# A change to a kernel

A Trainium2 kernel in raw Bass. Each change is traced through the code before it is run; then its result is given, and at the end why.

## The inputs

From the reference program:

~~~python
D_MODEL = 2048
BATCH = 1
SEQ = 256
DEPTH = 2
MIX_WIDTH = D_MODEL
HEAD_DIM = 128
ATTN_WIDTH = MIX_WIDTH // 2
N_HEADS = ATTN_WIDTH // HEAD_DIM
POOL_WIDTH = MIX_WIDTH - ATTN_WIDTH
POOL_WINDOWS = (2, 4, 8, 16)
N_POOL_GROUPS = len(POOL_WINDOWS)
POOL_GROUP = POOL_WIDTH // N_POOL_GROUPS
IN_WIDTH = 3 * ATTN_WIDTH + POOL_WIDTH
DILATED_CONFIGS = ((128, 1), (512, 4), (2048, 16))
Q_BLOCK = 64
ROPE_DIM = HEAD_DIM // 4
ROPE_THETA = 500000.0
D_FF = 4 * D_MODEL
EPS = 1e-6
NEG_BIG = -1e30
kernel_name = "hybrid_dilated_attn_multiscale_pool_encoder"
_drawn_inputs = setup_inputs
def setup_inputs(seed: int = 0) -> dict:
    key = jax.random.key(seed)
    ks = jax.random.split(key, 16)
    f32 = jnp.float32
    def gain(k, n):
        return 1.0 + 0.05 * jax.random.normal(k, (DEPTH, n), f32)
    x = jax.random.normal(ks[0], (BATCH, SEQ, D_MODEL), f32)
    positions = jnp.broadcast_to(jnp.arange(SEQ, dtype=jnp.int32), (BATCH, SEQ))
    return {
        "x": x,
        "positions": positions,
        "g_mix_pre": gain(ks[1], D_MODEL),
        "w_in": jax.random.normal(ks[2], (DEPTH, D_MODEL, IN_WIDTH), f32) * D_MODEL ** -0.5,
        "g_attn_out": gain(ks[3], ATTN_WIDTH),
        "w_pool": jax.random.normal(ks[4], (DEPTH, N_POOL_GROUPS, POOL_GROUP, POOL_GROUP), f32) * POOL_GROUP ** -0.5,
        "pool_scale": 1.0 + 0.1 * jax.random.normal(ks[5], (DEPTH, POOL_WIDTH), f32),
        "g_pool_out": gain(ks[6], POOL_WIDTH),
        "w_out": jax.random.normal(ks[7], (DEPTH, MIX_WIDTH, D_MODEL), f32) * MIX_WIDTH ** -0.5,
        "g_mix_post": gain(ks[8], D_MODEL),
        "g_ffn_pre": gain(ks[9], D_MODEL),
        "w_up": jax.random.normal(ks[10], (DEPTH, D_MODEL, D_FF), f32) * D_MODEL ** -0.5,
        "w_down": jax.random.normal(ks[11], (DEPTH, D_FF, D_MODEL), f32) * D_FF ** -0.5,
        "g_ffn_post": gain(ks[12], D_MODEL),
    }
def setup_inputs(seed=0):
    import zlib
    import numpy as np
    out = dict(_drawn_inputs(seed))
    spreads = {}
    factors = {}
    for name, (base, spread) in spreads.items():
        noise = np.random.default_rng([zlib.crc32(name.encode()), seed]).standard_normal(out[name].shape)
        drawn = base * np.exp(spread * noise) if base else spread * noise
        out[name] = __import__('jax').numpy.asarray(drawn.astype(out[name].dtype))
    for name, factor in factors.items():
        out[name] = (out[name] * factor).astype(out[name].dtype)
    return out
~~~

## The kernel

This version passes the check below. Parts that the changes do not touch are left out, as marked.

~~~python
import numpy as np
import concourse.bass as bass
from concourse import mybir
F32 = mybir.dt.float32
F32R = mybir.dt.float32r
I32 = mybir.dt.int32
ALU = mybir.AluOpType
ACT = mybir.ActivationFunctionType
AX = mybir.AxisListType
P = 128
D = 2048
SEQ = 256
DEPTH = 2
T = SEQ // P
HALF_W = D // 2
HEADS = HALF_W // 128
WINDOWS = (2, 4, 8, 16)
GROUP = HALF_W // len(WINDOWS)
D_FF = 4 * D
# ... lines 20 to 23 left out
CH = 512
KT = D // P
PAIRS = 4
FF_GROUPS = D_FF // D
UNITS_A = 8
CHUNKS = D // CH
# ... lines 30 to 36 left out
ACC_F = ACC_B2 + CHUNKS
ACC_LAYER = ACC_F + FF_GROUPS * 2 * CHUNKS
TB_Y = 4
TB_QK = 6
# ... lines 41 to 50 stand in the diff
SQ_F = 26
SQ_LAYER = 34
RS_X1, RS_P, RS_A, RS_POST1, RS_X2, RS_POST2 = 0, 2, 3, 4, 6, 8
RS_LAYER = 10
COL_X1, COL_P, COL_A, COL_POST1, COL_X2, COL_POST2 = 0, 2, 4, 6, 8, 10
G_MIX, G_FFN, G_ATTN, G_POOL, G_LAYER = 0, 16, 32, 40, 48
# ... lines 57 to 65 left out
XG_SLOTS = 2
# ... lines 67 to 70 left out
def build(nc, x_in, positions, g_mix_pre, w_in, g_attn_out, w_pool, pool_scale, g_pool_out,
          w_out, g_mix_post, g_ffn_pre, w_up, w_down, g_ffn_post, out):
# ... lines 73 to 78 left out
    def at(name, shape, dtype, offset):
        return nc.alloc_sbuf_tensor_at(name, shape, dtype, offset=offset)
    def own(name, shape, dtype=F32):
        return at(name, shape, dtype, region(4 * int(np.prod(shape[1:]))))
    x = own("x", [P, T, D])
    raw = own("raw", [P, RAW, 2 * CH])
# ... lines 85 to 87 left out
    h_hi = at("h_hi", [P, KT, SEQ], F32R, r_h)
    h_lo = at("h_lo", [P, KT, SEQ], F32R, r_h + 4 * KT * SEQ)
# ... lines 90 to 100 left out
    acc = at("acc", [P, T, D], F32, r_acc)
# ... lines 102 to 115 left out
    ident = own("ident", [P, P])
    bias = own("bias", [P, T, SEQ])
    band = own("band", [P, len(WINDOWS), T, BAND])
    rows_mix = at("rows_mix", [2 * KT, P], F32, r_f)
    rows_others = at("rows_others", [4 * KT, P], F32, r_f + 4 * P)
    gains_d = own("gains_d", [P, 2, DEPTH + 1, KT])
    gains_half = own("gains_half", [P, 2, DEPTH + 1, KT // 2])
    gain = own("gain", [P, G_LAYER])
    cos_t = own("cos_t", [P, T, ROPE // 2])
    sin_t = own("sin_t", [P, T, ROPE // 2])
    pos_i = own("pos_i", [P, T], I32)
# ... lines 127 to 141 left out
    acc_bank = [nc.alloc_psum_tensor(f"acc_bank{t}", [P, CH], F32) for t in range(T)]
    t_bank = [nc.alloc_psum_tensor(f"t_bank{n}", [P, CH], F32) for n in range(2)]
    s_bank = [nc.alloc_psum_tensor(f"s_bank{n}", [P, CH], F32) for n in range(2)]
    o_bank = nc.alloc_psum_tensor("o_bank", [P, CH], F32)
    ssa_bank = nc.alloc_psum_tensor("ssa_bank", [P, CH], F32)
    sem = nc.alloc_semaphore
    gains_loaded, others_loaded, pos_loaded = (sem("gains_loaded"), sem("others_loaded"),
                                               sem("pos_loaded"))
    ones_made, warm_done = sem("ones_made"), sem("warm_done")
    x_loaded = [sem(f"x_loaded{n}") for n in range(3)]
    raw_loaded = [sem(f"raw_loaded{p}") for p in range(RAW)]
    pool_w_loaded, scale_loaded = sem("pool_w_loaded"), sem("scale_loaded")
    post_row_loaded = sem("post_row_loaded")
    stored = sem("stored")
    hi_made, lo_made, w_used = sem("hi_made"), sem("lo_made"), sem("w_used")
    acc_done = sem("acc_done")
    acc_free = [sem(f"acc_free{t}") for t in range(T)]
    tb_done = [sem(f"tb_done{n}") for n in range(2)]
# ... lines 160 to 165 stand in the diff
    setup_done, gains_turned, gains_ready, gain_ready = (sem("setup_done"), sem("gains_turned"),
                                                         sem("gains_ready"), sem("gain_ready"))
    ident_made, table_step, band_ready, bias_ready = (sem("ident_made"), sem("table_step"),
                                                      sem("band_ready"), sem("bias_ready"))
    angle_ready, rope_table_ready = sem("angle_ready"), sem("rope_table_ready")
    pooled_done, pooled_ready, y_done, y_ready = (sem("pooled_done"), sem("pooled_ready"),
                                                  sem("y_done"), sem("y_ready"))
    rope_step = sem("rope_step")
    s_done, score_ready, max_ready = sem("s_done"), sem("score_ready"), sem("max_ready")
    exp_done, rden_ready, prob_ready = sem("exp_done"), sem("rden_ready"), sem("prob_ready")
    o_done, o_squared, o_summed = sem("o_done"), sem("o_squared"), sem("o_summed")
    ssa_done = sem("ssa_done")
    def h_cols(t):
        return slice(t * P, (t + 1) * P)
    def c_cols(c):
        return slice(c * CH, (c + 1) * CH)
# ... lines 182 to 187 stand in the diff
        else:
            eng.wait_ge(w_used, RING + PAIRS * hu + PAIRS)
# ... lines 190 to 197 stand in the diff
                for p in range(PAIRS):
                    sp.wait_ge(lo_made, hu * PAIRS + p + 1)
                    src = w[ld(l, 1), ld(row + p * 2 * P, 2 * P), ld(col, CH)]
                    sp.dma_start(raw[:, p, :].rearrange("p (k c) -> p k c", k=2),
                                 src.rearrange("a (k p) c -> p (a k) c", p=P)
                                 ).then_inc(raw_loaded[p], 16)
            def load_unit(w, l, row, col, hu):
                load_half(w, l, row, col, hu)
                load_half(w, l, row + HALF_W, col, hu + 1)
            def load_post_row(g, l):
                src = g[ld(l, 1), :].to_broadcast([P, D])
                sp.dma_start(post_row[:, :], src).then_inc(post_row_loaded, 16)
            def load_group(l, g):
                hu = l * HU_LAYER + HU_F + g * HU_GROUP
                with sp.Fori(0, CHUNKS) as u:
# ... lines 213 to 222 stand in the diff
                             ).then_inc(pool_w_loaded, 16)
                sp.dma_start(scale_row[:, :], pool_scale[ld(l, 1), :].to_broadcast([P, HALF_W])
                             ).then_inc(scale_loaded, 16)
                with sp.Fori(0, 6) as u:
                    load_unit(w_in, l, 0, u * CH, hu + 4 + u * 2)
                sp.wait_ge(post_ready, T_INIT + l * 4 * CHUNKS)
                load_post_row(g_mix_post, l)
                with sp.Fori(0, CHUNKS) as c:
                    load_half(w_out, l, HALF_W, c * CH, hu + HU_B1 + c)
                with sp.Fori(0, CHUNKS) as c:
                    load_half(w_out, l, 0, c * CH, hu + HU_B2 + c)
                with sp.Fori(0, FF_GROUPS - 1) as g:
                    load_group(l, g)
                sp.wait_ge(post_ready, T_INIT + l * 4 * CHUNKS + 2 * CHUNKS)
# ... lines 237 to 239 left out
            for t in range(T):
                for c in range(CHUNKS):
                    sp.wait_ge(x_ready, 16 * DEPTH + t * CHUNKS + c + 1)
                    sp.dma_start(out_rows[t][:, c_cols(c)], x[:, t, c_cols(c)]).then_inc(stored, 16)
            sp.wait_ge(stored, 16 * T * CHUNKS)
        @block.tensor
        def _(pe):
            def pair(t, p, hu, half, hi, lo, k0, bank, first, last, result):
# ... lines 248 to 253 left out
                for k in range(2):
                    kt = k0 + 2 * p + k
                    xh, xl = hi[:, kt, h_cols(t)], lo[:, kt, h_cols(t)]
                    wh = w_hi[:, slot, c_cols(k)]
                    wl = w_lo[:, slot, c_cols(k)]
                    pe.matmul(bank[:, :], xh, wh, start=begin and k == 0, stop=False)
                    pe.matmul(bank[:, :], xh, wl, start=False, stop=False)
                    mm = pe.matmul(bank[:, :], xl, wh, start=False, stop=end and k == 1)
# ... lines 262 to 265 left out
            def unit(hu, result, hi, lo, before=None):
                for n in range(4):
                    t, half = n // 2, n % 2
                    for p in range(PAIRS):
                        if before is not None:
                            before(n, p)
                        pair(t, p, hu + half, half, hi, lo, 8 * half, acc_bank[t],
                             half == 0, half == 1, result)
            def h_turns(l, h, which):
                for i in which:
# ... lines 276 to 282 stand in the diff
                                          ident[:, :])
                    tr.then_inc(tb_done[i % 2], 1)
            def h_first_unit(l, h):
                def before(n, p):
                    if (n, p) == (1, 1):
# ... lines 288 to 296 stand in the diff
                pe.sem_inc(acc_free[n], 1)
            pe.wait_ge(ident_made, 2)
            pe.wait_ge(gains_loaded, 16)
# ... lines 300 to 314 stand in the diff
                    if g >= 2:
                        pe.wait_ge(pooled_ready, l * 4 + g - 1)
                    for ct in range(2):
                        ch = g * GROUP + ct * P
                        src = [proj[:, ch // CH, t, ch % CH:ch % CH + P] for t in range(T)]
                        dst = s_bank[g % 2]
                        o = ct * SEQ
                        pe.matmul(dst[:, o:o + BAND], src[0], band[:, g, 0, :],
                                  start=True, stop=False)
                        pe.matmul(dst[:, o + BAND_AT:o + BAND], src[1],
                                  band[:, g, 1, 0:BAND - BAND_AT], start=False, stop=True)
                        mm = pe.matmul(dst[:, o + BAND:o + SEQ], src[1],
                                       band[:, g, 1, BAND - BAND_AT:BAND], start=True, stop=True)
                    mm.then_inc(pooled_done, 1)
                def pool_out(g):
# ... lines 330 to 334 left out
                    for t in range(T):
                        for ct in range(2):
                            mm = pe.matmul(s_bank[g % 2][:, t * GROUP:(t + 1) * GROUP],
                                           pooled_t[:, 2 * g + ct, h_cols(t)],
                                           w_pool_s[:, 2 * g + ct, :], start=ct == 0, stop=ct == 1)
                    mm.then_inc(y_done, 1)
                def y_turn(i):
                    t, c = Y_ORDER[i]
                    pe.wait_ge(y_ready, l * 4 + 2 * c + 2)
                    if i >= 2:
                        pe.wait_ge(xg_ready, l * XG_LAYER + XG_Y + i - 1)
                    for j in range(4):
                        tr = pe.transpose(t_bank[i % 2][:, h_cols(j)],
                                          y[:, c, t, h_cols(j)], ident[:, :])
                    tr.then_inc(tb_done[i % 2], 1)
                def turn_qk(c):
                    if c == 0:
                        pe.wait_ge(rope_step, l * 12 + 12)
                    for e in range(2):
# ... lines 354 to 356 left out
                        else:
                            pe.wait_ge(xg_ready, l * XG_LAYER + XG_Y + 3 + e)
# ... lines 359 to 363 left out
                        tr.then_inc(tb_done[e], 1)
# ... lines 365 to 376 left out
                def turn_probs(c):
                    for e in range(2):
# ... lines 379 to 385 left out
                        tr.then_inc(tb_done[e], 1)
                def mix_values(c):
                    if c == 0:
                        for t in range(T):
                            pe.wait_ge(acc_free[t], a0 + 8 + 1)
                    else:
                        pe.wait_ge(xg_ready, l * XG_LAYER + XG_O + c)
# ... lines 393 to 401 left out
                def with_v0(n, p):
                    if (n, p) == (0, 2):
                        for t in range(T):
                            pe.wait_ge(acc_free[t], a0 + 2 + 1)
# ... lines 406 to 431 left out
                pe.wait_ge(st_lo, xg0 + XG_O)
# ... lines 433 to 445 left out
                for c0 in range(0, CHUNKS, 2):
                    for t in range(T):
                        for c in (c0, c0 + 1):
                            for p in range(PAIRS):
                                if c == 0 and t == 0:
                                    pe.wait_ge(st_lo, xg0 + XG_O + p + 1)
# ... lines 452 to 469 left out
                def turn_f(g, u, t):
# ... lines 471 to 475 left out
                    tr.then_inc(tb_done[t], 1)
                def group(g, first, last):
                    hu = hu0 + HU_F + g * HU_GROUP
                    r = a0 + ACC_F + g * (2 * CHUNKS)
                    h_before = h_first_unit(l, 1) if first else None
                    def up_first(n, p):
                        if h_before is not None:
                            h_before(n, p)
                        if (n, p) == (3, 2):
                            turn_f(g, 0, 0)
                    unit(hu, r, h_hi, h_lo, up_first)
                    with pe.Fori(1, CHUNKS) as u:
# ... lines 488 to 492 left out
                        unit(hu + u * 2, r + u, h_hi, h_lo, up_next)
# ... lines 494 to 498 left out
                    def down_last(n, p):
                        if (n, p) in ((2, 3), (3, 1)):
                            with pe.If(l < DEPTH - 1):
                                h_turns(l + 1, 0, (0, 1) if n == 2 else (2, 3))
                    unit(hu + 2 * CHUNKS, r + CHUNKS, f_hi, f_lo, down_first)
                    with pe.Fori(1, CHUNKS - 1 if last else CHUNKS) as c:
                        unit(hu + 2 * CHUNKS + c * 2, r + CHUNKS + c, f_hi, f_lo)
                    if last:
                        unit(hu + HU_GROUP - 2, r + 2 * CHUNKS - 1, f_hi, f_lo, down_last)
                group(0, True, False)
                with pe.Fori(1, FF_GROUPS - 1) as g:
                    group(g, False, False)
                group(FF_GROUPS - 1, False, True)
        @block.scalar
        def _(act):
            def split_hi(hu, half, which=range(PAIRS)):
                for p in which:
# ... lines 516 to 529 stand in the diff
                    act.wait_ge(x_ready, l * 16 + 8 * h + i + 1)
                    if h or i:
                        act.wait_ge(sq_done, l * SQ_LAYER + (0, SQ_H2)[h] + i)
                    act.activation(junk[:, :], x[:, t, c_cols(c)], ACT.Square,
                                   accum_out=ss_x[:, t, c:c + 1]).then_inc(sq_done, 1)
            def h_first_unit(l, h, hu):
                split_hi(hu + 1, 1, (1, 2, 3))
                h_squares(l, h, 0)
                h_chunks(l, h, range(4, 8))
                h_squares(l, h, 1)
            def take_proj(l, u, t):
                act.wait_ge(rstd_ready, T + l * RS_LAYER + RS_X1 + t + 1)
                result_stands(act, t, l * ACC_LAYER + u, l * HU_LAYER + u * 2 + 1)
                act.mul(proj_out(u, t), acc_bank[t][:, :], rstd[:, COL_X1 + t:COL_X1 + t + 1]
                        ).then_inc(acc_free[t], 1)
            def proj_out(u, t):
# ... lines 546 to 571 stand in the diff
                xg0 = l * XG_LAYER
                h_first_unit(l, 0, hu0)
                take_proj(l, 0, 0)
                split_hi(hu0 + 2, 0)
                split_hi(hu0 + 3, 1)
                take_proj(l, 0, 1)
                with act.Fori(1, 6) as u:
                    take_proj(l, u, 0)
                    split_hi(hu0 + u * 2 + 2, 0)
                    split_hi(hu0 + u * 2 + 3, 1)
                    take_proj(l, u, 1)
                with act.If(l < 1):
# ... lines 584 to 588 left out
                def take_pooled(g):
                    act.wait_ge(pooled_done, l * 4 + g + 1)
                    act.copy(pooled_t[:, 2 * g:2 * g + 2, :],
                             s_bank[g % 2][:, :].rearrange("p (c n) -> p c n", c=2)
# ... lines 593 to 596 left out
                split_hi(hu0 + 14, 0)
                split_hi(hu0 + 15, 1)
# ... lines 599 to 608 left out
                def take_qk(c):
                    for e in range(2):
                        act.wait_ge(tb_done[e], l * TB_LAYER + TB_QK + 2 * c + 1)
                        act.copy(qk_t[:, e, :], t_bank[e][:, :]).then_inc(tb_free[e], 1)
# ... lines 613 to 627 left out
                def take_probs_t(c):
                    for e in range(2):
                        act.wait_ge(tb_done[e], l * TB_LAYER + TB_QK + 2 * c + 2)
# ... lines 631 to 638 left out
                for c in range(CHUNKS):
# ... lines 640 to 649 left out
                    stationary_hi(xg0 + XG_O + c, f_hi[:, 2 * c:2 * c + 2, :], c % 2, 2)
                    split_hi(hu + 1, 1 - c % 2, (1, 2, 3))
# ... lines 652 to 654 left out
                    split_hi(hu + 2, c % 2, (0,))
                take_mix(1, CHUNKS - 1)
                split_hi(hu0 + HU_B2 + 1, 1, (1, 2, 3))
                def post_square(base, n, result, t, c):
                    act.wait_ge(acc_free[t], 1 + result + 1)
                    act.wait_ge(sq_done, l * SQ_LAYER + base + n)
                    act.activation(junk[:, :], acc[:, t, ld(c * CH, CH)], ACT.Square,
                                   accum_out=ss_post[:, t, ld(c, 1)]).then_inc(sq_done, 1)
                def mix_square(t, c):
                    post_square(SQ_B2, mix_order(t, c), a0 + ACC_B2 + c, t, c)
                mix_square(0, 0)
                mix_square(0, 1)
                split_hi(hu0 + HU_B2 + 2, 0)
                mix_square(1, 0)
                split_hi(hu0 + HU_B2 + 3, 1)
                mix_square(1, 1)
                hu_f = hu0 + HU_F
# ... lines 672 to 677 stand in the diff
                split_hi(hu_f + 1, 1, (0,))
                mix_square(1, 3)
                def activate(g, u, t):
                    act.wait_ge(rstd_ready, T + l * RS_LAYER + RS_X2 + t + 1)
                    result_stands(act, t, a0 + ACC_F + g * 8 + u,
# ... lines 683 to 686 left out
                    act.wait_ge(acc_free[t], 1 + a0 + ACC_F + g * 8 + u + 1)
                    act.activation(act_f[:, t, :], act_f[:, t, :], ACT.Square
                                   ).then_inc(f_ready, 1)
                def f_chunk_hi(g, u, t):
                    act.wait_ge(tb_done[t], l * TB_LAYER + TB_F + g * 4 + u + 1)
                    act.copy(f_out(f_hi, u, t), t_bank[t][:, :].rearrange("p (k n) -> p k n", k=4)
                             ).then_inc(fhi_made, 1)
                def up_unit(g, u, hu):
                    activate(g, u, 0)
                    split_hi(hu + 2, 0)
                    f_chunk_hi(g, u, 0)
                    split_hi(hu + 3, 1, (0, 1, 2))
                    activate(g, u, 1)
                    split_hi(hu + 3, 1, (3,))
                    f_chunk_hi(g, u, 1)
                def group(g, first, last):
                    hu = hu0 + HU_F + g * HU_GROUP
                    if first:
                        h_first_unit(l, 1, hu)
                    with act.Fori(0, CHUNKS) as u:
                        up_unit(g, u, hu + u * 2)
                    if not last:
                        with act.Fori(0, CHUNKS) as c:
                            split_hi(hu + 8 + c * 2 + 2, 0)
                            split_hi(hu + 8 + c * 2 + 3, 1)
                        return
                    r = a0 + ACC_F + g * 8 + CHUNKS
                    with act.Fori(0, CHUNKS - 1) as c:
                        post_square(SQ_F, c * 2, r + c, 0, c)
                        split_hi(hu + 8 + c * 2 + 2, 0)
                        split_hi(hu + 8 + c * 2 + 3, 1)
                        post_square(SQ_F, c * 2 + 1, r + c, 1, c)
                    c = CHUNKS - 1
# ... lines 720 to 725 stand in the diff
                    post_square(SQ_F, 2 * c + 1, r + c, 1, c)
                    act.wait_ge(sq_done, (l + 1) * SQ_LAYER)
                group(0, True, False)
                with act.Fori(1, FF_GROUPS - 1) as g:
# ... lines 730 to 732 left out
        def _(dve):
            def split_lo(hu, half, which=range(PAIRS)):
                for p in which:
                    dve.wait_ge(hi_made, hu * PAIRS + p + 1)
                    slot = half * PAIRS + p
                    dve.tensor_tensor(w_lo[:, slot, :], raw[:, p, :],
                                      w_hi[:, slot, :].bitcast(F32), ALU.subtract
                                      ).then_inc(lo_made, 1)
            def scaled(i, slot, bank, g, k):
                dve.wait_ge(st_lo, i + 1)
                dve.tensor_tensor(
                    xg[:, slot, :].rearrange("p (k n) -> p k n", k=k),
                    bank[:, :].rearrange("p (k n) -> p k n", k=k),
                    gain[:, g:g + k, None].to_broadcast([P, k, CH // k]), ALU.mult
                    ).then_inc(xg_ready, 1)
            def mean(col, src):
                dve.tensor_scalar(src, src, 1.0 / D, EPS, ALU.mult, ALU.add,
                                  accum_out=mean_sq[:, col:col + 1]).then_inc(mean_ready, 1)
            def add_posts(l, h, which):
                for i in which:
                    t, c = i // CHUNKS, i % CHUNKS
                    col = (COL_POST2, COL_POST1)[h] + t
                    dve.wait_ge(rstd_ready, l * RS_LAYER + h * (RS_POST1 + T) + t + 1)
                    dve.wait_ge(post_ready, l * 4 * CHUNKS + h * (2 * CHUNKS)
                                + (ff_order, mix_order)[h](t, c) + 1)
                    dve.scalar_tensor_tensor(x[:, t, c_cols(c)], acc[:, t, c_cols(c)],
                                             rstd[:, col:col + 1], x[:, t, c_cols(c)],
# ... lines 760 to 783 stand in the diff
            dve.tensor_copy(gain[:, G_MIX:G_MIX + KT], s_bank[0][:, 0:KT]).then_inc(gain_ready, 1)
            dve.tensor_copy(gains_d[:, 0, 0:DEPTH, :],
                            s_bank[0][:, 0:2 * KT].rearrange("p (l k) -> p l k", l=DEPTH)
                            ).then_inc(gains_ready, 1)
# ... lines 788 to 799 stand in the diff
                dve.tensor_copy(gain[:, at_col:at_col + n], s_bank[1][:, src:src + n]
                                ).then_inc(gain_ready, 1)
            dve.tensor_copy(gains_d[:, 1, 0:DEPTH, :],
                            s_bank[1][:, 0:2 * KT].rearrange("p (l k) -> p l k", l=DEPTH)
                            ).then_inc(gains_ready, 1)
            for n in range(2):
# ... lines 806 to 821 stand in the diff
                with dve.Fori(1, 6) as u:
                    split_lo(hu0 + u * 2 + 2, 0)
                    split_lo(hu0 + u * 2 + 3, 1)
                dve.wait_ge(rope_table_ready, 2)
                dve.wait_ge(st_lo, xg0 + XG_Y + XG_SLOTS)
                hr = ROPE // 2
                for t in range(T):
                    dve.wait_ge(acc_free[t], 1 + a0 + 6)
# ... lines 830 to 836 left out
                    for n, (a, b) in enumerate(((x1, cs), (x2, sn), (x2, cs), (x1, sn))):
                        dve.tensor_tensor(rope_tmp[:, n], a, b, ALU.mult).then_inc(rope_step, 1)
                    dve.wait_ge(rope_step, step + 4)
                    dve.tensor_tensor(x1, rope_tmp[:, 0], rope_tmp[:, 1], ALU.subtract
# ... lines 841 to 844 left out
                def scale_pooled(g):
                    dve.wait_ge(y_done, l * 4 + g + 1)
                    row = scale_row[:, g * GROUP:(g + 1) * GROUP]
                    dve.tensor_tensor(y[:, g // 2, :, (g % 2) * GROUP:(g % 2 + 1) * GROUP],
                                      s_bank[g % 2][:, :].rearrange("p (t n) -> p t n", t=T),
                                      row[:, None, :].to_broadcast([P, T, GROUP]), ALU.mult
                                      ).then_inc(y_ready, 1)
                dve.wait_ge(scale_loaded, l * 16 + 16)
                split_lo(hu0 + 14, 0, (0, 1))
# ... lines 854 to 860 left out
                for i in range(4):
                    t, c = Y_ORDER[i]
                    dve.wait_ge(tb_done[i % 2], l * TB_LAYER + TB_Y + i // 2 + 1)
# ... lines 864 to 866 left out
                dve.tensor_scalar(mean_sq[:, COL_P:COL_P + 2], ss_p[:, :], 1.0 / HALF_W, EPS,
                                  ALU.mult, ALU.add).then_inc(mean_ready, 1)
                def masked_scores(c):
                    for e in range(2):
                        h = 2 * c + e
                        dve.wait_ge(s_done, l * HEADS + h + 1)
                        if c > 0:
                            dve.wait_ge(tb_done[e], l * TB_LAYER + TB_QK + 2 * c)
                        dve.scalar_tensor_tensor(
                            probs[:, e].rearrange("p t n -> p (t n)"), s_bank[e][:, :],
                            float(P) ** -0.5, bias[:, :, :].rearrange("p t n -> p (t n)"),
                            ALU.mult, ALU.add).then_inc(score_ready, 1)
# ... lines 879 to 881 left out
                def normalised(c):
                    for e in range(2):
# ... lines 884 to 889 left out
                        dve.tensor_scalar(probs[:, e, 1, :], probs[:, e, 1, :], rden[:, h, 1:2],
                                          None, ALU.mult).then_inc(prob_ready, 1)
# ... lines 892 to 924 left out
                dve.tensor_scalar(mean_sq[:, COL_A:COL_A + 2], ssa_bank[:, 0:2],
                                  1.0 / HALF_W, EPS, ALU.mult, ALU.add).then_inc(mean_ready, 1)
# ... lines 927 to 953 left out
                def down_sum(g, c, t, first):
                    result_stands(dve, t, a0 + ACC_F + g * 8 + CHUNKS + c,
                                  hu0 + HU_F + g * HU_GROUP + 2 * CHUNKS + c * 2 + 1)
                    dst = acc[:, t, ld(c * CH, CH)]
                    if first:
                        dve.tensor_copy(dst, acc_bank[t][:, :]).then_inc(acc_free[t], 1)
# ... lines 960 to 962 left out
                def group(g, first, last):
# ... lines 964 to 976 left out
                    with dve.Fori(0, CHUNKS - 1 if last else CHUNKS) as c:
                        down_sum(g, c, 0, first)
                        split_lo(hu + 8 + c * 2 + 2, 0)
                        split_lo(hu + 8 + c * 2 + 3, 1)
# ... lines 981 to 984 left out
                    for src, at_col in ((gains_d, G_MIX), (gains_half, G_ATTN)):
                        n = 2 * src.shape[3]
                        dve.tensor_copy(gain[:, at_col:at_col + n],
                                        src[:, :, ld(l + 1, 1), :].rearrange("p y a k -> p (y a) k")
                                        ).then_inc(gain_ready, 1)
                    down_sum(g, c, 0, first)
                    mean_post(SQ_F, ff_order(0, c), COL_POST2, 0)
                    add_posts(l + 1, 0, range(4))
                    with dve.If(l < DEPTH - 1):
                        dve.wait_ge(gain_ready, 4 + 2 * l + 2)
                        h_chunks(l + 1, 0, (0, 1))
                        split_lo(hu + HU_GROUP, 0, (0, 1, 2))
                        h_chunks(l + 1, 0, (2, 3))
                        split_lo(hu + HU_GROUP, 0, (3,))
                    down_sum(g, c, 1, first)
                    with dve.If(l < DEPTH - 1):
                        split_lo(hu + HU_GROUP + 1, 1, (0,))
                    mean_post(SQ_F, ff_order(1, c), COL_POST2, 1)
                    with dve.If(l < DEPTH - 1):
                        split_lo(hu + HU_GROUP + 1, 1, (1,))
                group(0, True, False)
                with dve.Fori(1, FF_GROUPS - 1) as g:
                    group(g, False, False)
                group(FF_GROUPS - 1, False, True)
            add_posts(DEPTH, 0, range(4, 8))
        @block.gpsimd
        def _(pool):
            def stationary_lo(i, hi, lo, slot, k):
# ... lines 1013 to 1027 stand in the diff
                pool.tensor_tensor(rstd[:, col:col + n], mean_sq[:, col:col + n],
                                   minus_half[:, 0:n], ALU.pow).then_inc(rstd_ready, 1)
            def post_gain(l, h, t, c):
                pool.wait_ge(sq_done, l * SQ_LAYER + (SQ_F, SQ_B2)[h]
                             + (ff_order, mix_order)[h](t, c) + 1)
                part = acc[:, t, c_cols(c)]
                pool.tensor_tensor(part, part, post_row[:, c_cols(c)], ALU.mult
                                   ).then_inc(post_ready, 1)
            pool.sem_inc(st_lo, XG_SLOTS)
            pool.sem_inc(rstd_ready, T)
            pool.sem_inc(post_ready, T_INIT)
            pool.memset(ident[:, :], 0.0).then_inc(ident_made, 1)
            pool.memset(minus_half[:, :], -0.5).then_inc(table_step, 1)
            pool.wait_ge(ident_made, 1)
            pool.affine_select(ident[:, :], ident[:, :], [[-1, P]], ALU.not_equal, 1.0, base=0,
# ... lines 1043 to 1049 left out
            def rope_tables():
# ... lines 1051 to 1057 left out
                pool.wait_ge(pos_loaded, 16)
                step(pool.tensor_copy(pos_f[:, :], pos_i[:, :]))
# ... lines 1060 to 1098 left out
            def bias_table():
# ... lines 1100 to 1107 left out
                for dilation in (4, 16):
                    step(pool.tensor_scalar(tmp_i[:, :, :], d, 1.0 / dilation,
                                            -(dilation - 1) / (2.0 * dilation), ALU.mult, ALU.add))
                    step(pool.tensor_copy(m, tmp_i[:, :, :]))
                    step(pool.tensor_scalar(m, m, float(dilation), None, ALU.mult))
                    step(pool.tensor_tensor(m, d, m, ALU.subtract))
                    step(pool.tensor_scalar(m, m, 0.0, None, ALU.is_equal))
                    step(pool.tensor_tensor(c, c, m, ALU.add))
                step(pool.tensor_scalar(b, c, 0.0, NEG_BIG, ALU.is_equal, ALU.mult))
                for n in (2, 3):
                    step(pool.tensor_scalar(m, c, float(n), float(np.log(n)), ALU.is_equal,
                                            ALU.mult))
                    step(pool.tensor_tensor(b, b, m, ALU.add))
                pool.sem_inc(bias_ready, 1)
            def band_table():
                eye = tmp[0][:, :, 0:BAND]
                row = tmp[1][:, 0, :]
# ... lines 1125 to 1127 left out
                for n, w in enumerate(WINDOWS):
                    h = w // 2
                    step(pool.memset(row, 1.0 / w))
                    for i in range(h):
                        step(pool.memset(row[:, i:i + 1], 1.0 / (i + h)))
                    for i in range(SEQ - h + 1, SEQ):
                        step(pool.memset(row[:, i:i + 1], 1.0 / (SEQ - i + h)))
                    for jt in range(T):
                        b = band[:, n, jt, :]
                        at_i = jt * (BAND_AT - P)
                        step(pool.affine_select(b, row[:, jt * BAND_AT:jt * BAND_AT + BAND],
                                                [[-1, BAND]], ALU.is_ge, 0.0, base=h - at_i,
                                                channel_multiplier=1))
                        step(pool.affine_select(b, b, [[1, BAND]], ALU.is_ge, 0.0,
# ... lines 1142 to 1148 stand in the diff
                with pool.If(l < 1):
                    rope_tables()
                    bias_table()
                    band_table()
                for i in range(4):
                    t, c = Y_ORDER[i]
                    stationary_lo(xg0 + XG_Y + i, f_hi[:, 8 + 4 * c:12 + 4 * c, h_cols(t)],
                                  f_lo[:, 8 + 4 * c:12 + 4 * c, h_cols(t)], i % 2, 4)
                root(l, RS_P, COL_P, 2)
                for c in range(CHUNKS):
                    stationary_lo(xg0 + XG_O + c, f_hi[:, 2 * c:2 * c + 2, :],
                                  f_lo[:, 2 * c:2 * c + 2, :], c % 2, 2)
                root(l, RS_A, COL_A, 2)
                pool.wait_ge(post_row_loaded, l * 32 + 16)
                for t, c in ((0, 0), (0, 1), (1, 0), (1, 1), (0, 2)):
# ... lines 1164 to 1170 stand in the diff
                h_first_unit(l, 1)
                pool.wait_ge(post_row_loaded, l * 32 + 32)
                for c in range(CHUNKS - 1):
                    for t in range(T):
# ... lines 1175 to 1182 stand in the diff
        "w_out", "g_mix_post", "g_ffn_pre", "w_up", "w_down", "g_ffn_post")
def kernel(**inputs):
    import concourse.bacc as bacc
    from concourse.bass_utils import run_bass_kernel_spmd
    nc = bacc.Bacc("TRN2", target_bir_lowering=False, num_devices=1, dynamic_dma_scratch_size=1024)
    arrays, args = {}, []
    for name in _INS:
        a = np.ascontiguousarray(inputs[name])
        arrays[f"in_{name}"] = a
        args.append(nc.dram_tensor(f"in_{name}", a.shape, mybir.dt.from_np(a.dtype),
                                   kind="ExternalInput").ap())
    out = nc.dram_tensor("out", (1, SEQ, D), F32, kind="ExternalOutput").ap()
# ... lines 1195 to 1197 left out
~~~

## The check

Each version is built for the chip and then run in the instruction-level simulator with its race detector on. The run must end, and the outputs must be finite and agree with the reference within bounds. A version can fail by a data race, a semaphore race, a deadlock, NaN or inf, wrong values, a read of memory that it has not written, or a refusal by the build. The simulator fills memory that was never written with NaN and refuses most reads of bytes that still belong to an earlier tile. The race detector takes semaphore waits and drains, with what follows from them, as order. Queue order serves between TensorE's matmuls and transposes, except in the row-tile case below; on another engine it does not order a compute instruction's write after an earlier compute instruction's read, whatever the distance. It also counts as data races, when nothing orders them, two engines on one PSUM bank and 32-partition quadrant, reads included; two matmuls from different row tiles of one tiling mode into one bank and quadrant; and two Pool instructions in which different Q7 cores both read or both write the same 16 partitions, the cores being counted from each operand's start partition. A wait on an engine's compute instruction covers its earlier compute instructions. Most reads of SBUF or PSUM bytes last written under another tensor's name are refused, padding included.

## Change 1, to the kernel above

~~~diff
--- before.py
+++ after.py
@@ -41,10 +41,9 @@
 TB_H2 = 14
 TB_F = 18
 TB_LAYER = TB_F + FF_GROUPS * CHUNKS
-XG_Y = 8
-XG_O = 12
-XG_H2 = 16
-XG_LAYER = 24
+XG_Y = 0
+XG_O = 4
+XG_LAYER = 8
 SQ_Y = 8
 SQ_B2 = 10
 SQ_H2 = 18
@@ -160,6 +159,7 @@
     tb_free = [sem(f"tb_free{n}") for n in range(2)]
     x_ready, xg_ready = sem("x_ready"), sem("xg_ready")
     st_hi, st_lo = sem("st_hi"), sem("st_lo")
+    h_hi_made, h_lo_made = sem("h_hi_made"), sem("h_lo_made")
     sq_done, mean_ready, rstd_ready = sem("sq_done"), sem("mean_ready"), sem("rstd_ready")
     post_ready = sem("post_ready")
     f_ready, fhi_made, flo_made = sem("f_ready"), sem("fhi_made"), sem("flo_made")
@@ -182,6 +182,8 @@
     ld = bass.ds
     def f_out(dst, u, t):
         return dst[:, ld(u * 4, 4), h_cols(t)]
+    def h_pair(l, h, i):
+        return 2 * (l * 16 + h * 8 + i)
     def result_stands(eng, t, result, hu):
         if t == 0:
             eng.wait_ge(acc_done, result + 1)
@@ -190,8 +192,6 @@
     with nc.Block() as block:
         @block.sync
         def _(sp):
-            sp.dma_start(rows_mix[:, :], g_mix_pre.rearrange("l (k p) -> (l k) p", p=P)
-                         ).then_inc(gains_loaded, 16)
             x_rows = x_in[0].rearrange("(t p) d -> t p d", p=P)
             sp.dma_start(x[:, 0, 0:D // 2], x_rows[0][:, 0:D // 2]).then_inc(x_loaded[0], 16)
             def load_half(w, l, row, col, hu):
@@ -213,10 +213,22 @@
                     load_unit(w_up, l, 0, g * D + u * CH, hu + u * 2)
                 with sp.Fori(0, CHUNKS) as c:
                     load_unit(w_down, l, g * D, c * CH, hu + 2 * CHUNKS + c * 2)
+            load_half(w_in, 0, 0, 3 * HALF_W, 0)
+            sp.dma_start(x[:, 1, :], x_rows[1]).then_inc(x_loaded[2], 16)
+            row = 0
+            for g in (g_ffn_pre, g_attn_out, g_pool_out):
+                n = DEPTH * g.shape[1] // P
+                sp.dma_start(rows_others[row:row + n, :], g.rearrange("l (k p) -> (l k) p", p=P)
+                             ).then_inc(others_loaded, 16)
+                row += n
+            sp.dma_start(pos_i[:, :], positions[0].rearrange("(t p) -> p t", p=P),
+                         allow_slow_non_contiguous=True).then_inc(pos_loaded, 16)
             with sp.Fori(0, DEPTH) as l:
                 hu = l * HU_LAYER
-                with sp.Fori(0, 2) as u:
-                    load_unit(w_in, l, 0, 3 * HALF_W + u * CH, hu + u * 2)
+                with sp.If(l > 0):
+                    load_half(w_in, l, 0, 3 * HALF_W, hu)
+                load_half(w_in, l, HALF_W, 3 * HALF_W, hu + 1)
+                load_unit(w_in, l, 0, 3 * HALF_W + CH, hu + 2)
                 sp.wait_ge(acc_done, l * ACC_LAYER + 1)
                 sp.dma_start(w_pool_s[:, :, :],
                              w_pool[ld(l, 1)].rearrange("a g (c p) d -> p (a g c) d", p=P)
@@ -276,7 +288,7 @@
                     t, c = i // CHUNKS, i % CHUNKS
                     pe.wait_ge(x_ready, l * 16 + 8 * h + i + 1)
                     if i >= 2:
-                        pe.wait_ge(xg_ready, l * XG_LAYER + (0, XG_H2)[h] + i - 1)
+                        pe.wait_ge(h_lo_made, h_pair(l, h, i - 1))
                     for j in range(4):
                         tr = pe.transpose(t_bank[i % 2][:, h_cols(j)],
                                           x[:, t, c * CH + j * P:c * CH + (j + 1) * P],
@@ -288,9 +300,7 @@
                         h_turns(l, h, (4, 5))
                     if (n, p) == (2, 1):
                         h_turns(l, h, (6, 7))
-                    if p % 2 == 0:
-                        pe.wait_ge(st_lo, XG_SLOTS + l * XG_LAYER + (0, XG_H2)[h]
-                                   + 2 * n + p // 2 + 1)
+                    pe.wait_ge(h_lo_made, h_pair(l, h, 2 * n + p // 2) + p % 2 + 1)
                 return before
             pe.sem_inc(w_used, RING)
             for n in range(2):
@@ -300,15 +310,21 @@
             pe.transpose(s_bank[0][:, 0:2 * KT], rows_mix[:, :], ident[0:2 * KT, 0:2 * KT]
                          ).then_inc(gains_turned, 1)
             h_turns(0, 0, (0, 1))
-            pe.wait_ge(others_loaded, 16 * 3)
-            pe.transpose(s_bank[1][:, 0:4 * KT], rows_others[:, :], ident[0:4 * KT, 0:4 * KT]
-                         ).then_inc(gains_turned, 1)
-            h_turns(0, 0, (2, 3))
+            def others_turn():
+                pe.wait_ge(others_loaded, 16 * 3)
+                pe.transpose(s_bank[1][:, 0:4 * KT], rows_others[:, :], ident[0:4 * KT, 0:4 * KT]
+                             ).then_inc(gains_turned, 1)
             with pe.Fori(0, DEPTH) as l:
                 hu0 = l * HU_LAYER
                 a0 = l * ACC_LAYER
                 xg0 = XG_SLOTS + l * XG_LAYER
-                unit(hu0, a0, h_hi, h_lo, h_first_unit(l, 0))
+                h_before = h_first_unit(l, 0)
+                def first_before(n, p):
+                    if (n, p) in ((0, 0), (3, 0)):
+                        with pe.If(l < 1):
+                            h_turns(0, 0, (2, 3)) if n == 0 else others_turn()
+                    h_before(n, p)
+                unit(hu0, a0, h_hi, h_lo, first_before)
                 with pe.Fori(1, 6) as u:
                     unit(hu0 + u * 2, a0 + u, h_hi, h_lo)
                 def pooled(g):
@@ -516,14 +532,21 @@
                     act.wait_ge(raw_loaded[p], hu * 16 + 16)
                     act.wait_ge(w_used, hu * PAIRS + p + 1)
                     act.copy(w_hi[:, half * PAIRS + p, :], raw[:, p, :]).then_inc(hi_made, 1)
+            def h_hi_pair(bank, g, dst):
+                for n in range(2):
+                    for j in (2 * n, 2 * n + 1):
+                        hi = act.mul(dst[:, j, :], bank[:, h_cols(j)],
+                                     gain[:, g + j:g + j + 1])
+                    hi.then_inc(h_hi_made, 1)
             def stationary_hi(i, dst, slot, k):
                 act.wait_ge(xg_ready, i + 1)
                 act.copy(dst, xg[:, slot, :].rearrange("p (k n) -> p k n", k=k)).then_inc(st_hi, 1)
             def h_chunks(l, h, which):
                 for i in which:
                     t, c = i // CHUNKS, i % CHUNKS
-                    stationary_hi(l * XG_LAYER + (0, XG_H2)[h] + i,
-                                  h_hi[:, 4 * c:4 * c + 4, h_cols(t)], i % 2, 4)
+                    act.wait_ge(tb_done[i % 2], l * TB_LAYER + (0, TB_H2)[h] + i // 2 + 1)
+                    h_hi_pair(t_bank[i % 2], (G_MIX, G_FFN)[h] + 4 * c,
+                              h_hi[:, 4 * c:4 * c + 4, h_cols(t)])
             def h_squares(l, h, t):
                 for c in range(CHUNKS):
                     i = t * CHUNKS + c
@@ -546,26 +569,20 @@
                 if isinstance(u, int):
                     return proj[:, u, t, :]
                 return proj[:, ld(u, 1), t, :].rearrange("p a c -> p (a c)")
+            x_rows = x_in[0].rearrange("(t p) d -> t p d", p=P)
+            act.dma_start(rows_mix[:, :], g_mix_pre.rearrange("l (k p) -> (l k) p", p=P)
+                          ).then_inc(gains_loaded, 16)
+            act.dma_start(x[:, 0, D // 2:], x_rows[0][:, D // 2:]).then_inc(x_loaded[1], 16)
             act.wait_ge(ones_made, 1)
             act.copy(warm[:, :], ones[:, :]).then_inc(warm_done, 1)
-            x_rows = x_in[0].rearrange("(t p) d -> t p d", p=P)
-            act.wait_ge(x_loaded[0], 16)
-            row = 0
-            for g in (g_ffn_pre, g_attn_out, g_pool_out):
-                n = DEPTH * g.shape[1] // P
-                act.dma_start(rows_others[row:row + n, :], g.rearrange("l (k p) -> (l k) p", p=P)
-                              ).then_inc(others_loaded, 16)
-                row += n
-            act.dma_start(x[:, 0, D // 2:], x_rows[0][:, D // 2:]).then_inc(x_loaded[1], 16)
-            act.dma_start(pos_i[:, :], positions[0].rearrange("(t p) -> p t", p=P),
-                          allow_slow_non_contiguous=True).then_inc(pos_loaded, 16)
+            act.wait_ge(gain_ready, 1)
+            h_chunks(0, 0, (0,))
             split_hi(0, 0, (0,))
-            act.dma_start(x[:, 1, :], x_rows[1]).then_inc(x_loaded[2], 16)
-            h_chunks(0, 0, (0, 1))
-            split_hi(0, 0, (1, 2))
-            h_chunks(0, 0, (2, 3))
-            split_hi(0, 0, (3,))
+            h_chunks(0, 0, (1,))
+            split_hi(0, 0, (1, 2, 3))
+            h_chunks(0, 0, (2,))
             split_hi(1, 1, (0,))
+            h_chunks(0, 0, (3,))
             with act.Fori(0, DEPTH) as l:
                 hu0 = l * HU_LAYER
                 a0 = l * ACC_LAYER
@@ -672,6 +689,7 @@
                 mix_square(0, 2)
                 mix_square(0, 3)
                 split_hi(hu_f, 0)
+                act.wait_ge(gain_ready, 4 + 2 * l)
                 h_chunks(l, 1, (0, 1))
                 mix_square(1, 2)
                 h_chunks(l, 1, (2, 3))
@@ -720,6 +738,7 @@
                     post_square(SQ_F, 2 * c, r + c, 0, c)
                     with act.If(l < DEPTH - 1):
                         split_hi(hu + HU_GROUP, 0)
+                        act.wait_ge(gain_ready, 4 + 2 * l + 2)
                         h_chunks(l + 1, 0, (0, 1))
                         h_chunks(l + 1, 0, (2, 3))
                         split_hi(hu + HU_GROUP + 1, 1, (0,))
@@ -760,24 +779,33 @@
                                              ALU.mult, ALU.add).then_inc(x_ready, 1)
             def h_chunks(l, h, which):
                 for i in which:
-                    dve.wait_ge(tb_done[i % 2], l * TB_LAYER + (0, TB_H2)[h] + i // 2 + 1)
-                    scaled(l * XG_LAYER + (0, XG_H2)[h] + i, i % 2, t_bank[i % 2],
-                           (G_MIX, G_FFN)[h] + 4 * (i % CHUNKS), 4)
+                    t, c = i // CHUNKS, i % CHUNKS
+                    g = (G_MIX, G_FFN)[h] + 4 * c
+                    for n in range(2):
+                        dve.wait_ge(h_hi_made, h_pair(l, h, i) + 2)
+                        for j in (2 * n, 2 * n + 1):
+                            lo = dve.scalar_tensor_tensor(
+                                h_lo[:, 4 * c + j, h_cols(t)], t_bank[i % 2][:, h_cols(j)],
+                                gain[:, g + j:g + j + 1],
+                                h_hi[:, 4 * c + j, h_cols(t)].bitcast(F32),
+                                ALU.mult, ALU.subtract)
+                        lo.then_inc(h_lo_made, 1)
             def mean_x(l, h, t):
                 dve.wait_ge(sq_done, l * SQ_LAYER + (0, SQ_H2)[h] + 4 + 4 * t)
                 mean((COL_X1, COL_X2)[h] + t, ss_x[:, t, :])
-            def h_first_unit(l, h, hu):
-                add_posts(l, h, (4, 5))
+            def h_first_unit(l, h, hu, late=True):
+                if late:
+                    add_posts(l, h, (4, 5))
                 split_lo(hu + 1, 1, (2, 3))
                 mean_x(l, h, 0)
                 h_chunks(l, h, (4, 5))
-                add_posts(l, h, (6, 7))
+                if late:
+                    add_posts(l, h, (6, 7))
                 h_chunks(l, h, (6, 7))
             dve.sem_inc(lo_made, RAW)
             dve.sem_inc(flo_made, T)
             dve.memset(ones[:, :], 1.0).then_inc(ones_made, 1)
             dve.memset(rstd[:, :], 1.0).then_inc(setup_done, 1)
-            dve.memset(acc[:, 1, :], 0.0).then_inc(setup_done, 1)
             dve.memset(gains_d[:, :, DEPTH, :], 0.0).then_inc(setup_done, 1)
             dve.memset(gains_half[:, :, DEPTH, :], 0.0).then_inc(setup_done, 1)
             dve.wait_ge(gains_turned, 1)
@@ -788,12 +816,19 @@
             dve.wait_ge(x_loaded[0], 16)
             dve.sem_inc(x_ready, 2)
             dve.wait_ge(gain_ready, 1)
-            h_chunks(0, 0, (0, 1))
-            split_lo(0, 0, (0, 1))
             dve.wait_ge(x_loaded[1], 16)
             dve.sem_inc(x_ready, 2)
-            h_chunks(0, 0, (2, 3))
-            split_lo(0, 0, (2, 3))
+            h_chunks(0, 0, (0,))
+            split_lo(0, 0, (0,))
+            h_chunks(0, 0, (1,))
+            split_lo(0, 0, (1, 2, 3))
+            h_chunks(0, 0, (2,))
+            split_lo(1, 1, (0,))
+            h_chunks(0, 0, (3,))
+            split_lo(1, 1, (1,))
+            dve.wait_ge(x_loaded[2], 16)
+            dve.sem_inc(x_ready, 4)
+            h_first_unit(0, 0, 0, False)
             dve.wait_ge(gains_turned, 2)
             half = KT // 2
             for at_col, n, src in ((G_FFN, KT, 0), (G_ATTN, half, 2 * KT), (G_POOL, half, 3 * KT)):
@@ -806,16 +841,15 @@
                 src = s_bank[1][:, (2 + n) * KT:(3 + n) * KT]
                 dve.tensor_copy(gains_half[:, n, 0:DEPTH, :],
                                 src.rearrange("p (l k) -> p l k", l=DEPTH)).then_inc(gains_ready, 1)
-            split_lo(1, 1, (0, 1))
             dve.wait_ge(gain_ready, 4)
             dve.wait_ge(gains_ready, 4)
-            dve.wait_ge(setup_done, 4)
-            dve.wait_ge(x_loaded[2], 16)
+            dve.wait_ge(setup_done, 3)
             with dve.Fori(0, DEPTH) as l:
                 hu0 = l * HU_LAYER
                 a0 = l * ACC_LAYER
                 xg0 = l * XG_LAYER
-                h_first_unit(l, 0, hu0)
+                with dve.If(l > 0):
+                    h_first_unit(l, 0, hu0)
                 split_lo(hu0 + 2, 0)
                 mean_x(l, 0, 1)
                 split_lo(hu0 + 3, 1)
@@ -1013,15 +1047,8 @@
                 pool.wait_ge(st_hi, i + 1)
                 pool.tensor_tensor(lo, xg[:, slot, :].rearrange("p (k n) -> p k n", k=k),
                                    hi.bitcast(F32), ALU.subtract).then_inc(st_lo, 1)
-            def h_chunks(l, h, which):
-                for i in which:
-                    t, c = i // CHUNKS, i % CHUNKS
-                    stationary_lo(l * XG_LAYER + (0, XG_H2)[h] + i,
-                                  h_hi[:, 4 * c:4 * c + 4, h_cols(t)],
-                                  h_lo[:, 4 * c:4 * c + 4, h_cols(t)], i % 2, 4)
             def h_first_unit(l, h):
                 root(l, (RS_X1, RS_X2)[h], (COL_X1, COL_X2)[h])
-                h_chunks(l, h, range(4, 8))
                 root(l, (RS_X1, RS_X2)[h] + 1, (COL_X1, COL_X2)[h] + 1)
             def root(l, rs, col, n=1):
                 pool.wait_ge(mean_ready, l * RS_LAYER + rs + 1)
@@ -1142,7 +1169,6 @@
                                                 base=at_i + h - 1, channel_multiplier=-1))
                         step(pool.tensor_tensor(b, b, eye[:, jt, :], ALU.subtract))
                 pool.sem_inc(band_ready, 1)
-            h_chunks(0, 0, range(4))
             with pool.Fori(0, DEPTH) as l:
                 xg0 = l * XG_LAYER
                 h_first_unit(l, 0)
@@ -1164,7 +1190,6 @@
                     post_gain(l, 1, t, c)
                 root(l, RS_POST1, COL_POST1)
                 post_gain(l, 1, 0, 3)
-                h_chunks(l, 1, range(4))
                 post_gain(l, 1, 1, 2)
                 root(l, RS_POST1 + 1, COL_POST1 + 1)
                 post_gain(l, 1, 1, 3)
@@ -1175,8 +1200,6 @@
                         post_gain(l, 0, t, c)
                 root(l, RS_POST2, COL_POST2)
                 post_gain(l, 0, 0, CHUNKS - 1)
-                with pool.If(l < DEPTH - 1):
-                    h_chunks(l + 1, 0, range(4))
                 root(l, RS_POST2 + 1, COL_POST2 + 1)
                 post_gain(l, 0, 1, CHUNKS - 1)
 _INS = ("x", "positions", "g_mix_pre", "w_in", "g_attn_out", "w_pool", "pool_scale", "g_pool_out",
~~~

### Trace

1. Hunks in order.
 - Constants: `XG_Y` 0, `XG_O` 4, `XG_LAYER` 8, `XG_H2` gone.
 - New semaphores `h_hi_made`, `h_lo_made`; new `h_pair`.
 - SP: `rows_mix` load leaves; half unit 0, `x[:, 1]`, `rows_others` and `pos_i` loads are hoisted; `If(l > 0)` guards half unit 0 in the loop.
 - PE: `h_turns` and the first unit wait on `h_lo_made`; turns 2, 3 and the second gain transpose move into unit 0.
 - ACT: `h_hi_pair` multiplies `t_bank` by `gain` into `h_hi`; two loads are issued from ACT; two `gain_ready` waits.
 - DVE: `h_lo` from `t_bank`, `gain`, `h_hi`; the `acc[:, 1]` memset goes; `setup_done` 4 to 3; prologue reordered; `If(l > 0)`.
 - Pool: all `h_chunks` removed.

2. `xg` counts. Chunk i in `scaled` waits `st_lo >= i + 1`, and `st_lo` starts at 2. With 8 entries a layer, Y entries are 0..3 and O entries 4..7. Layer 1 Y0 is index 8 and waits `st_lo >= 9`, so index 6 is finished, the last user of slot 0. `y_turn(2)` waits `xg_ready >= 8l + 1`, which is Y0. `turn_qk` waits 8l + 3 + e, which is Y2 or Y3. `mix_values(c)` waits 8l + 4 + c, c O-chunks done. DVE's `wait_ge(st_lo, xg0 + XG_Y + XG_SLOTS)` becomes 8l + 2, so every earlier entry is consumed. Printed users agree.

3. `h_lo_made` counts. Each chunk gives 2. PE at (n, p) reads kt = 8·half + 2p + k, so c = 2·half + p//2 and i = 4t + c = 2n + p//2; the j pair is p%2. (0,0) waits 1, (1,1) waits 2·2 + 2 = 6, (3,3) waits 14 + 2 = 16. DVE publishes pair n after j = 2n, 2n+1. These match. Layer 1, h=0 starts at 32, and layer 0 gave 2·16. PE's read of `h_hi` is ordered through DVE, which waited `h_pair + 2` on `h_hi_made`.

4. Can ACT and DVE meet on one `t_bank`? DVE waits both ACT increments of chunk i before reading bank i%2. ACT may then be on chunk i+1, the other bank. ACT's chunk i+2 waits `tb_done`, whose transpose waits `h_lo_made >= h_pair(i + 1)`, that is chunks up to i finished. PE's overwrite is covered likewise. Next writers: `up_first` calls `h_before` first at (3,2), waiting 2·7 + 1, so chunk 6 in bank 0 is done before `turn_f(g, 0, 0)`. `y_turn` comes after (3,3), when chunk 7 is done. No bank conflict in printed lines.

5. Operand legality. `act.mul(dst[:, j, :], bank, gain column)` reads PSUM with an SBUF pointer scale. The DVE `scalar_tensor_tensor` has one PSUM tensor input, one SBUF tensor input and an SBUF pointer scalar, all from partition 0. The Trainium skill (PSUM page) allows at most one PSUM tensor input for VectorE, which holds. hi is the F32R copy of the fp32 product, lo is product minus hi, as before.

6. `gain` ordering. ACT waits `gain_ready` 1 in the prologue, when G_MIX is written. Setup gives 4 in all (1 + 3), each layer adds 2. The h=1 wait 4 + 2l and the next-layer wait 4 + 2l + 2 match. The later DVE overwrite of columns 0..31 follows `h_hi_made` waits on ACT's reads, and its own h_lo reads are returned through PE's `h_lo_made` wait and `acc_done`. Setup writes to G_FFN and beyond touch other columns than ACT's G_MIX reads. Closed.

7. Removed memset and add. Did `acc[:, 1]` zeros feed anything else? They fed `add_posts(0, 0, 4..7)`, now skipped by `late=False` and `If(l > 0)`. `x_ready` in layer 0, h=0 is 2 + 2 + 4 = 8, as 8 expects. `setup_done` is incremented by rstd, gains_d and gains_half: 3. `rstd` memset precedes `mean_ready` on DVE, so Pool's root is ordered after it.

8. Prologue liveness. PE turns 0, 1 need `x_ready` 2. ACT chunk 0 needs `gain_ready` 1 and `tb_done[0]` 1. DVE chunk 0 follows, `h_lo_made` = 2, and PE turn 2 waits exactly 2. DVE `split_lo(0, 0, (0,))` needs ACT's split after chunk 0. ACT chunk 1 then DVE chunk 1 give 4, and turn 3 waits 4. ACT splits 1..3, chunk 2, split hu 1 p0, chunk 3; DVE takes the same order. `split_lo(1, 1, (1,))` waits hi_made 6, from ACT's `h_first_unit`, which needs nothing further from DVE. Then `x_ready` reaches 8; PE at (1,1) turns 4, 5 with waits 6 and 8, both reached after chunk 3.
   - At (2,1) turns 6, 7 wait 10 and 12: DVE chunks 4, 5. DVE's `mean_x` waits `sq_done` 4, which ACT posts before chunks 4..7. No cycle.

9. `gains_turned` 2 now comes at (3,0), which needs up to chunk 5. DVE waits for it only after chunks 6, 7, and those turns are issued at (2,1). Unit 0 needs lo for hu 1, all four, done earlier. Closed. Pool's tables start after the second root, whose mean follows DVE's `gains_turned` 2 wait, so any table scratch sharing the rows' space is written after PE read `rows_others`.

10. Loads. `lo_made` starts at `RAW`, so hoisted half unit 0 passes waits 1..4; hu 1 waits 5..8, given by the hu 0 splits. The `If(l > 0)` keeps one load per half unit, so `raw_loaded` counts stay. `x_loaded` and `others_loaded` have full-count waits.

11. Layer end. ACT does post_square (0,3), `split_hi(hu + 16)`, the gain wait, then chunks 0, 1. Split p3 needs the `w_used` of pair (2,3), issued after turns 0, 1, which need `add_posts`, which need only the square already made. At (3,1) turns 2, 3 wait for chunks 0 and 1, served by ACT and DVE without further PE work. DVE's gain copy precedes `down_sum` of the last chunk, so ACT's wait ends.

12. Does the middle of the layer close a cycle? DVE now needs ACT's hi before each h chunk; ACT has `mix_square(1, 2)` between chunks (0, 1) and (2, 3), waiting for DVE's take of (1, 2). DVE's order there is left out, as are the exact PE turn positions. ACT's order is unchanged there apart from a gain wait already satisfied. This stays unresolved by printed lines.

13. WAR on `h_hi` and `h_lo`: ACT waits a `tb_done` of a transpose issued after all older readers of those columns, and TensorE's matmuls complete in program order by the Trainium skill (PSUM page). DVE inherits it through `h_hi_made`. For x, DVE's later `add_posts` follows the same chain.

14. Weighing: no fault appears in the printed lines. The riskiest new access is the shared read of `t_bank` by ACT and DVE, closed by `dve.wait_ge(h_hi_made, h_pair(l, h, i) + 2)` and by PE's `h_lo_made` wait. The remaining doubt is a deadlock in the unprinted mid-layer DVE order. The forecast is a pass.

Verdict before the run: it passes the check (chance of passing: 79 in 100).

### Result

The version passed the check.

## Why change 1 passed

A near version failed with a data race:

~~~text
PsumBankConflict: PSUM bank conflict (core 0): DVE READ(t_bank0) and the earlier Activation READ(t_bank0) both use PSUM bank 2, partitions 0-31, and nothing orders them: the earlier instruction is Activation instruction #7 and engine DVE is only synchronized with Activation instructions through #5.
Prior Instruction I-4687 : ACT Activation out=[dt.float32r@h_hi_53_set+768:[[4096, 128], [1, 128]]] in=[dt.float32@t_bank0_set+384:[[512, 128], [1, 128]], 0, dt.float32@gain_85_set+3:[[48, 128], [1, 1]], 0] func=ActivationFunctionType.Identity  update:S[h_hi_made]++1
[cut]
~~~

From that version to this one:

~~~diff
--- before.py
+++ after.py
@@ -783,5 +783,5 @@
                     g = (G_MIX, G_FFN)[h] + 4 * c
                     for n in range(2):
-                        dve.wait_ge(h_hi_made, h_pair(l, h, i) + n + 1)
+                        dve.wait_ge(h_hi_made, h_pair(l, h, i) + 2)
                         for j in (2 * n, 2 * n + 1):
                             lo = dve.scalar_tensor_tensor(
~~~

`h_hi_pair` on ACT and `h_chunks` on DVE now both read one bank, `t_bank[i % 2]`. ACT multiplies columns j = 0, 1 and increments `h_hi_made`, then does j = 2, 3 and increments again. The line that keeps DVE off the bank is `dve.wait_ge(h_hi_made, h_pair(l, h, i) + 2)`, which stands before every DVE read of the chunk.

The near version waited for `h_pair(l, h, i) + n + 1`. At n = 0 DVE could start after ACT's first two multiplies, while the last two were still reading. The message shows this: the ACT instruction writes `h_hi` at offset 768 = 3·256 and reads `t_bank0` at offset 384 = 3·128, so j = 3 of chunk 0 (`gain` offset 3). It is ACT #7, while DVE is synchronized only through #5, the end of the first pair. The bytes would differ at n = 0, yet the bank and partitions 0-31 are the same. The message and the Trainium skill's PSUM page agree that two reads by different engines on one bank and quadrant conflict.

ACT's return to the bank is closed by PE's `pe.wait_ge(h_lo_made, h_pair(l, h, i - 1))` before the transpose and by ACT's own `tb_done` wait.

On a chip. No chip run of this version is shown, and a pass in the simulator leaves that open.

The trace in hindsight. The forecast was right. Step 4 decided it: DVE waits for both ACT increments of a chunk, and ACT comes back to that bank only behind a transpose that PE issues once DVE is done with it. Step 14 names the same shared bank and the same wait as the riskiest access. Step 1 miscounts one item: the diff adds three `gain_ready` waits on ACT (1, `4 + 2 * l` and `4 + 2 * l + 2`), not two; step 6 lists all three, so nothing rests on the slip. Step 12 left open whether the unprinted DVE order in the middle of the layer closes a cycle, and the exact turn positions; the pass settles that in the simulator. Step 13 covers the stationary buffers partly through reader positions that are not printed, and step 4 likewise limits itself to printed neighbours.

To carry over. When a change lets ACT and DVE read the same PSUM bank directly in a pipeline, check that the later engine waits for the earlier engine's last read of that bank, not just for the columns it needs, and that the next writer and reader wait for both.
